# A change to a kernel

A Trainium2 kernel in raw Bass. Each change is traced through the code before it is run; then its result is given, and at the end why.

## The inputs

From the reference program:

~~~python
D_MODEL = 1024
BATCH = 1
SEQ = 256
DEPTH = 2
EPS = 1e-6
HEAD_DIM = 64
Q_BLOCK = 128
LRU_WIDTH = 512
LRU_BLOCKS = 8
LRU_BLOCK = LRU_WIDTH // LRU_BLOCKS
CONV_WIDTH = 4
LRU_C = 8.0
NSA_HEADS = 8
NSA_KV_GROUPS = 2
NSA_HPG = NSA_HEADS // NSA_KV_GROUPS
CMP_LEN = 32
CMP_STRIDE = 16
CMP_HIDDEN = 128
SLC_LEN = 64
SLC_TOPN = 8
WIN = 512
FORCE_SCORE = 1e4
DSA_HEADS = 16
DSA_KV_HEADS = 2
DSA_HPG = DSA_HEADS // DSA_KV_HEADS
IDX_HEADS = 8
IDX_DIM = 64
IDX_TOPK_MAX = 256
D_FF = -(-8 * D_MODEL // (3 * 256)) * 256
NSA_Q = NSA_HEADS * HEAD_DIM
NSA_KV = NSA_KV_GROUPS * HEAD_DIM
IN0_SIZES = (LRU_WIDTH, LRU_WIDTH, NSA_Q, NSA_KV, NSA_KV, NSA_KV, NSA_KV, NSA_KV, NSA_KV, NSA_HEADS * 3)
IN0 = sum(IN0_SIZES)
MIX0 = LRU_WIDTH + NSA_Q
IN1_SIZES = (DSA_HEADS * HEAD_DIM, DSA_KV_HEADS * HEAD_DIM, DSA_KV_HEADS * HEAD_DIM, IDX_HEADS * IDX_DIM, IDX_DIM, IDX_HEADS)
IN1 = sum(IN1_SIZES)
MIX1 = DSA_HEADS * HEAD_DIM
CTX_LEN = 256
GRID_W = 64
SGU_HEADS = 4
def setup_inputs(seed=0):
    out = dict(first_inputs(seed))
    for name, value in second_inputs(seed + 1).items():
        if name != "x":
            out[name + "_2"] = value
    return out
def setup_inputs(seed=0):
    import zlib
    import numpy as np
    out = dict(_drawn_inputs(seed))
    spreads = {}
    factors = {'l0_norm_mix': 3.662,
     'l0_norm_ffn': 3.116,
     'l0_mod_b': 3.351,
     'l0_conv_b': 5.316,
     'l0_lru_ba': 8.0,
     'l0_lru_bx': 8.0,
     'l0_cmp_pe_k': 6.521,
     'l0_cmp_w1_k': 2.673,
     'l1_norm_mix': 3.104,
     'l1_norm_ffn': 3.239,
     'l1_mod_b': 3.961,
     'ctx_2': 3.563,
     'b_ada_2': 4.067,
     'sgu_norm_2': 8.0,
     'b_sgu_2': 8.0,
     'q_lora_norm_2': 8.0,
     'kv_lora_norm_2': 8.0,
     'q_norm_2': 8.0,
     'k_norm_2': 8.0}
    for name, (base, spread) in spreads.items():
        noise = np.random.default_rng([zlib.crc32(name.encode()), seed]).standard_normal(out[name].shape)
        drawn = base * np.exp(spread * noise) if base else spread * noise
        out[name] = __import__('jax').numpy.asarray(drawn.astype(out[name].dtype))
    for name, factor in factors.items():
        out[name] = (out[name] * factor).astype(out[name].dtype)
    return out
~~~

## The kernel

This version passes the check below. Parts that the changes do not touch are left out, as marked.

~~~python
from contextlib import ExitStack
import numpy as np
import concourse.bass as bass
from concourse import mybir
F32 = mybir.dt.float32
ACT = mybir.ActivationFunctionType
ALU = mybir.AluOpType
X = mybir.AxisListType.X
P = 128
D = 1024
DC = D // P
T = 256
# ... lines 13 to 20 left out
LRU = 512
LC = LRU // P
# ... lines 23 to 61 left out
def ada_after(extra):
    out, step = {}, -1
    for key in ffn_pieces(0, extra):
        step += key[0] == "wg"
        if key[0] == "ada":
            f = min(4 * step + 3, FC - 1)
# ... lines 68 to 71 left out
ADA_AT = {
    "start": ada(0, 0, 4),
    "lru": ada(0, 4, 8),
    "attention0": ada(0, 8, 12) + ada(1, 0, 4),
# ... lines 76 to 80 left out
def weight_pieces():
    out = list(ADA_AT["start"])
    out += [("in0", s) for s in (1, 0, 2, 3, 4)]
    out += [("lru",), ("cmp",)] + ADA_AT["lru"] + ADA_AT["attention0"]
    out += [("out", 0, 0), ("out", 0, 1)]
    out += ffn_pieces(0, ADA_AT["ffn0"]) + ADA_AT["norm1"]
    out += [("in1", s) for s in range(4)] + ADA_AT["attention1"] + [("out", 1, 0), ("out", 1, 1)]
    out += ffn_pieces(1, ADA_AT["ffn1"])
# ... lines 89 to 98 left out
def program(nc, A):
    ctx = ExitStack()
    with ctx:
# ... lines 102 to 105 left out
        ring = sb("ring", SLOTS * SLOT)
# ... lines 107 to 153 left out
        n_dma = {"lru": 4, "cmp": 2, "mla": 4, "moe": GE, "out": 1}
# ... lines 155 to 167 left out
        slots_released = sem("slots_released")
# ... lines 169 to 172 left out
        pe_to_dve, dve_read = sem("pe_to_dve"), sem("dve_read")
        pe_to_act, act_read = sem("pe_to_act"), sem("act_read")
        pe_phase, act_phase, dve_phase = sem("pe_phase"), sem("act_phase"), sem("dve_phase")
        dve_chain, act_chain = sem("dve_chain"), sem("act_chain")
        dve_made_for_pe, act_made_for_pe = sem("dve_made_for_pe"), sem("act_made_for_pe")
        dve_made_for_act, act_made_for_dve = sem("dve_made_for_act"), sem("act_made_for_dve")
# ... lines 179 to 191 left out
        class Arena:
            def __init__(self, at=0):
                self.at = at
            def take(self, *shape):
# ... lines 196 to 203 left out
                elif len(shape) == 3:
# ... lines 205 to 214 left out
        lam = small[:, 64:84]
        a0 = Arena(2304)
        axp = a0.take(LC, T + 3)
        xc = a0.take(LC, T)
        gg = a0.take(LC, T)
        rr = a0.take(LC, T)
        ii = a0.take(LC, T)
        aa = a0.take(LC, T)
        th = a0.take(LC, T)
# ... lines 224 to 227 left out
        ft = [a0.take(CMP_STRIDE, 2, NBLK) for _ in range(2)]
# ... lines 229 to 250 left out
        yT = v3(scr, 0, DC, T)
# ... lines 252 to 283 left out
        xsT = [am.take(DC, NE * CAP) for _ in range(2)]
        ys = [am.take(NG, D) for _ in range(2)]
        xs = [am.take(DC, P) for _ in range(2)]
        hid = [brow[:, s * 512:(s + 1) * 512] for s in range(2)]
        hidT = [am.take(4, P) for _ in range(2)]
# ... lines 289 to 303 left out
        def source(key):
# ... lines 305 to 317 left out
            if kind == "lru":
# ... lines 319 to 364 left out
        def _(sp):
# ... lines 366 to 369 left out
            for t, names in enumerate(VEC_NAMES):
                o = 0
                for n in names:
# ... lines 373 to 376 left out
                    elif len(a.shape) == 2:
# ... lines 378 to 400 left out
            while k < len(pieces):
                key = pieces[k]
                if key[0] == "moe":
                    layer, per = key[1], 12
                    with sp.Fori(0, NG) as g:
                        for m in range(per):
                            _, _, kind, _, s = pieces[k + m]
# ... lines 408 to 447 left out
        def _(pe):
            n = {"dve": 0, "act": 0, "columns_read": 0, "jobs_read": 0, "piece": 0, "phase": 0, "ln": 0, "unit": 0, "ada": 0, "gu": 0,
                 "squares": 0, "h": 0, "turned": 0, "from_act": 0, "from_dve": 0}
            ada_log = []
            owed = []
            def mm(out, lhsT, rhs, start=True, stop=True, signal=None):
# ... lines 454 to 456 left out
                elif owed:
# ... lines 458 to 466 left out
            def barrier():
                n["phase"] += 1
                pe.drain().then_inc(pe_phase, 1)
# ... lines 470 to 474 left out
            def from_act():
                n["from_act"] += 1
                pe.wait_ge(act_made_for_pe, n["from_act"])
# ... lines 478 to 498 left out
            def release():
                owed.append(1)
            def settle():
                while owed:
                    owed.pop(0)
                    pe.drain().then_inc(slots_released, 1)
# ... lines 505 to 528 left out
            def ada_columns():
                k = n["ada"] - 1
                matrix, s = ada_log[-1]
                lo, m = (0, 1) if matrix < 2 else (1, 2)
                pe.wait_ge(ada_copied, k + 1)
                if k >= 1:
                    pe.wait_ge(ada_read, k)
                for j in range(4):
                    mm(banks[3][:, j * m:(j + 1) * m], brow[:, (k % 2) * 512 + j * P:(k % 2) * 512 + (j + 1) * P],
                       selector[:, lo:lo + m], signal=ada_cols if j == 3 else None)
            def ada_pieces(keys, turn_last=True):
                for key in keys:
                    w = use(key).rearrange("p (c n) -> p c n", c=DC)
                    k = n["ada"]
                    if k >= 1:
                        pe.wait_ge(ada_copied, k)
                    if n["act"] > n["jobs_read"]:
                        pe.wait_ge(act_read, n["act"])
                        n["jobs_read"] = n["act"]
                    for c in range(DC):
                        j = c % 4
                        mm(banks[2][32 * j:32 * j + 32, :], csil[:, c, :], w[:, c, :], start=(c < 4),
                           stop=(c >= 4), signal=ada_rows if c == DC - 1 else None)
                    release()
                    if n["ada"] > n["turned"]:
                        ada_columns()
                        n["turned"] += 1
                    n["ada"] += 1
                    ada_log.append(key[1:])
                if turn_last and n["ada"] > n["turned"]:
                    ada_columns()
                    n["turned"] += 1
            def accumulate(out_bank0, lhs, rhs, first, last):
# ... lines 562 to 570 left out
            def out_proj(keys, y):
                for half, key in enumerate(keys):
# ... lines 573 to 576 left out
                    release()
            def ffn(layer, extra):
                keys = ffn_pieces(layer, extra)
                steps = -(-F // 512)
                def down(f, wdp, k, rel):
                    pe.wait_ge(act_ready, f_base + f + 1)
                    accumulate(4, wdp[:, k, :], actT[:, f % 4, :], f == 0, f == FC - 1)
                    if rel:
                        release()
                f_base = n["gu"]
                at = 0
                for s in range(steps):
# ... lines 589 to 591 left out
                    for k in range(nf):
# ... lines 593 to 596 left out
                        elif f == 0:
# ... lines 598 to 611 left out
                    release()
                    release()
# ... lines 614 to 616 left out
                    while at < len(keys) and keys[at][0] == "ada":
                        mods_.append(keys[at])
                        at += 1
                    ada_pieces(mods_, s == steps - 1)
                n["gu"] += FC
                settle()
            def attention(N, S, V, n_blocks, pt_, pr_, fill=()):
                u0 = n["unit"]
                for i in range(N + 3):
                    if i < N:
                        u = u0 + i
                        if u >= 2:
                            pe.wait_ge(exp_done, u - 1)
                        S(i, banks[4 + u % 2])
                    if 2 <= i < N + 2:
                        u = u0 + i - 2
                        pe.wait_ge(probs_ready, u + 1)
                        if u >= 2:
                            pe.wait_ge(turned_copied, u - 1)
                        nb = n_blocks(i - 2)
                        for b in range(nb):
                            turn(banks[6 + u % 2][:, b * P:(b + 1) * P],
                                 pr_[:, u % 2, b * P:(b + 1) * P], turned if b == nb - 1 else None)
                    if i >= 3:
                        u = u0 + i - 3
                        pe.wait_ge(turned_copied, u + 1)
                        V(i - 3, pt_[:, u % 2, :])
                    if fill and i % 2 == 1 and i // 2 < len(fill):
                        ada_pieces([fill[i // 2]], i // 2 == len(fill) - 1)
                n["unit"] += N
# ... lines 647 to 662 left out
            from_act()
            ada_pieces(ADA_AT["start"])
# ... lines 665 to 668 left out
            for m in range(LC):
                b = bank_for_dve()
                to_T(b[:, 0:T], w, m * P, P, signal=pe_to_dve)
            release()
            w = use(("in0", 0)).rearrange("p (c n) -> p c n", c=DC)
            for m in range(LC):
                b = bank_for_act()
                to_T(b[:, 0:T], w, m * P, P, signal=pe_to_act)
            release()
# ... lines 678 to 681 left out
            release()
# ... lines 683 to 693 left out
            release()
# ... lines 695 to 703 left out
            release()
            wl = use(("lru",))
            wax = wl[:, 0:512].rearrange("p (i a j) -> p i a j", i=2, a=LC)
            for m in range(LC):
                b = bank_for_act()
                from_dve()
                for i in range(2):
                    for h in range(2):
                        lo = h * HD
                        mm(b[lo:lo + HD, i * T:(i + 1) * T], wax[lo:lo + HD, i, m, :],
                           xc[lo:lo + HD, m, :], start=True, stop=True,
                           signal=pe_to_act if i and h else None)
            b = bank_for_act()
            w = use(("cmp",)).rearrange("p (i c n) -> p i c n", i=2, c=CMP_STRIDE)
            for kv in range(2):
                from_dve()
                for c in range(CMP_STRIDE):
# ... lines 721 to 726 stand in the diff
            for g in range(2):
                mm(b[g * HD:(g + 1) * HD, 0:NBLK], w2[:, 0, :], h1[:, 0, g, :])
            for j in range(4):
                for g in range(2):
                    mm(b[32 * j:32 * j + NBLK, 64 + g * HD:64 + (g + 1) * HD],
                       h1[:, 1, g, :], w2[:, 1, :],
                       signal=pe_to_dve if j == 3 and g else None)
            for _ in range(2):
                release()
            from_dve()
            for t in range(NT):
                for g in range(2):
                    b = bank_for_dve()
                    mm(b[:, 0:P], ident, cmp_mask[:, t, 0:P], start=True, stop=False)
                    for c in range(4):
# ... lines 742 to 747 stand in the diff
                for i in range(2):
                    turn(b[:, i * P:(i + 1) * P],
                         pc[:, t, 4 * i:4 * i + 4, :].rearrange("p a b -> p (a b)"),
                         pe_to_dve if i else None)
            from_dve()
# ... lines 753 to 763 left out
            def V(i, ptu):
# ... lines 765 to 768 left out
                o = bank[0][lo:lo + HD, 0:P]
                h = 4 * g + c
                mm(o, vc[32 * c:32 * c + NBLK, g, :],
                   pcT[32 * c:32 * c + NBLK, g, qt * P:(qt + 1) * P], start=True, stop=False)
                for s, vt in enumerate((vs0, vw0)):
                    for k in range(nb):
# ... lines 775 to 781 stand in the diff
            settle()
            norm(hT)
            ffn(0, ADA_AT["ffn0"])
            norm(hT)
            ada_pieces(ADA_AT["norm1"])
            for c in range(DC):
# ... lines 788 to 792 left out
            release()
            release()
# ... lines 795 to 813 left out
            release()
            release()
# ... lines 816 to 848 left out
            attention(len(units1), S1, V1, lambda i: 2 * (units1[i][0] + 1), pt1, pr1, ADA_AT["attention1"])
            mixed()
            out_proj([("out", 1, 0), ("out", 1, 1)], yT)
            settle()
            norm(hT)
            ffn(1, ADA_AT["ffn1"])
            norm(hT, False)
            def mixers(layer, stream):
# ... lines 857 to 867 left out
                if full_:
# ... lines 869 to 871 left out
                    release()
                release()
                from_act()
# ... lines 875 to 879 left out
                if full_:
# ... lines 881 to 887 left out
                    release()
# ... lines 889 to 938 left out
                from_act()
                head_sums(ksq, lambda c: lsq[:, 3, :])
                if not full_:
                    spread_keys_rms()
                    release()
                    settle()
                    return
                from_act()
# ... lines 947 to 995 left out
                release()
                release()
                attention(len(units2), S2, V2, lambda i: nk // P, pt2, pr2)
                mixed()
                out_proj([("out2", layer, 0), ("out2", layer, 1)], yT)
                settle()
            def route(layer, stream):
# ... lines 1003 to 1027 left out
                from_act()
# ... lines 1029 to 1041 left out
            def experts(layer, streams):
# ... lines 1043 to 1049 left out
                with pe.Fori(0, NG) as g:
# ... lines 1051 to 1070 left out
                    pe.drain().then_inc(gu_done, 1)
# ... lines 1072 to 1093 left out
                    pe.drain().then_inc(y_ready, 1)
# ... lines 1095 to 1114 left out
        def _(act):
            n = {"act": 0, "phase": 0, "ln": 0, "chain": 0, "gu": 0, "unit": 0, "from_dve": 0,
                 "x": 0, "xn": 0, "ada": 0, "from_pe": 0}
            def barrier():
                n["phase"] += 1
                act.drain().then_inc(act_phase, 1)
                act.wait_ge(pe_phase, n["phase"])
                act.wait_ge(dve_phase, n["phase"])
            def link(ins):
                n["chain"] += 1
                ins.then_inc(act_chain, 1)
                act.wait_ge(act_chain, n["chain"])
# ... lines 1127 to 1131 left out
            def from_dve():
                n["from_dve"] += 1
                act.wait_ge(dve_made_for_act, n["from_dve"])
            def preload(function):
                nc.scalar.activation(small[:, 118:119], ones[:, 0:1], function)
            def norm(src, dst, xn_, B, std_, sq, chunks=True, scale=None):
# ... lines 1138 to 1147 left out
                for c in range(DC if B else 0):
                    n["xn"] += 1
                    act.wait_ge(xn_ready, n["xn"])
                    nc.scalar.activation(dst[:, c, :], xn_[:, c, :], ACT.Identity, bias=B(c),
                                         scale=scale(c) if scale else 1.0).then_inc(h_ready, 1)
            def ada_pieces(count):
                for _ in range(count):
                    k = n["ada"]
                    n["ada"] += 1
                    act.wait_ge(ada_rows, k + 1)
                    if k >= 2:
                        act.wait_ge(ada_cols, k - 1)
                    nc.scalar.copy(brow[:, (k % 2) * 512:(k % 2 + 1) * 512], banks[2][:, :])\
                        .then_inc(ada_copied, 1)
            def ffn(extra):
                at = ada_after(extra)
                preload(ACT.Silu)
                for f in range(FC):
# ... lines 1166 to 1172 left out
                    ada_pieces(at.get(f, 0))
            def attention(N, segs, pr_, pt_, scale, nb_of, sums, negs, fill=0):
                u0 = n["unit"]
                scale_of = scale if callable(scale) else lambda i: scale
                preload(ACT.Exp)
                for i in range(N + 2):
                    if i >= 2:
                        u = u0 + i - 2
                        nb = nb_of(i - 2)
                        act.wait_ge(turned, u + 1)
                        nc.scalar.copy(pt_[:, u % 2, 0:nb * P], banks[6 + u % 2][:, 0:nb * P])\
                            .then_inc(turned_copied, 1)
                    if i < N:
                        u = u0 + i
                        nb = nb_of(i)
                        nk = nb * P // segs
                        act.wait_ge(negmax_ready, u + 1)
                        for s in range(segs):
                            ins = nc.scalar.activation(
                                pr_[:, u % 2, s * nk:(s + 1) * nk], banks[4 + u % 2][:, s * nk:(s + 1) * nk],
                                ACT.Exp, bias=negs[:, (u % 2) * 2 + s:(u % 2) * 2 + s + 1],
                                scale=scale_of(i),
                                accum_out=sums[:, (u % 2) * 2 + s:(u % 2) * 2 + s + 1])
                        ins.then_inc(exp_done, 1)
                    if i % 2 == 1 and i // 2 < fill:
                        ada_pieces(1)
                n["unit"] += N
            negs, sums = small[:, 84:88], small[:, 88:92]
# ... lines 1201 to 1205 left out
            link(nc.scalar.activation(lam[:, 0:4], vec("l0_lru_lambda", 0, 4), ACT.Abs))
            link(nc.scalar.activation(lam[:, 4:8], lam[:, 0:4], ACT.Exp, scale=-1.0))
            nc.scalar.activation(lam[:, 8:12], lam[:, 4:8], ACT.Ln, bias=1.0).then_inc(act_made_for_dve, 1)
            ada_pieces(len(ADA_AT["start"]))
            from_dve()
            norm(xT, hT, xn, lambda c: mod(0, 0, c), std, hT, False)
            for m in range(LC):
                b = job()
                nc.scalar.activation(gg[:, m, :], b[:, 0:T], ACT.Gelu_apprx_tanh).then_inc(act_read, 1)
# ... lines 1215 to 1225 left out
            b = job()
            nc.scalar.activation(gts.rearrange("p t h k -> p (t h k)"), b[:, 0:48], ACT.Sigmoid)\
                .then_inc(act_read, 1)
            for m in range(LC):
                b = job()
                nc.scalar.activation(rr[:, m, :], b[:, 0:T], ACT.Sigmoid, bias=vec("l0_lru_ba", m))
# ... lines 1232 to 1254 stand in the diff
            ffn(ADA_AT["ffn0"])
            norm(xT, hT, xn, lambda c: mod(1, 0, c), std, hT)
            ada_pieces(len(ADA_AT["norm1"]))
            for m in range(1, 8, 2):
                b = job()
# ... lines 1260 to 1266 left out
            for t in range(NT):
                for m in range(4):
# ... lines 1269 to 1272 left out
                    nc.scalar.activation(rel[:, k % 2, :], b[:, :], ACT.Relu, scale=HD ** -0.5)\
                        .then_inc(act_read, 1)
                    act.drain().then_inc(act_made_for_dve, 1)
            units1 = dsa_units()
            attention(len(units1), 2, pr1, pt1, HD ** -0.5, lambda i: 2 * (units1[i][0] + 1), sums, negs,
                      len(ADA_AT["attention1"]))
            norm(xT, hT, xn, lambda c: mod(1, 3, c), std, hT)
            ffn(ADA_AT["ffn1"])
            norm(xT, xT, xn, None, std, hT)
            def mixers(layer, stream):
# ... lines 1283 to 1295 left out
                act.drain().then_inc(act_made_for_pe, 1)
                from_dve()
                nc.scalar.activation(lrs, lrs, ACT.Sqrt).then_inc(act_made_for_dve, 1)
                ms = small[:, 112:114]
                if full_:
# ... lines 1301 to 1310 left out
                    act.drain().then_inc(act_made_for_dve, 1)
                from_pe()
                for g in range(2):
                    b = banks[6 + g][:, :].rearrange("p (c t) -> p c t", c=2)
                    nc.scalar.activation(ksq[:, g], b, ACT.Square)
                    nc.scalar.activation(kTn[:, g::2, T * stream:T * stream + T], b, ACT.Identity,
                                         scale=vec("k_nope", layer))
                act.drain().then_inc(act_made_for_pe, 1)
# ... lines 1319 to 1321 left out
                if full_:
                    from_pe()
                    for g in range(2):
                        b = banks[4 + g][:, :].rearrange("p (c t) -> p c t", c=2)
                        nc.scalar.activation(qsq[:, g], b, ACT.Square)
                        nc.scalar.activation(qTn[:, g::2, :], b, ACT.Identity, scale=vec("q_nope", layer))
# ... lines 1328 to 1330 left out
                    nc.scalar.activation(qraw if stream else qTr, b, ACT.Identity,
                                         scale=vec("q_rope", layer)).then_inc(act_read, 1)
                    act.drain().then_inc(act_made_for_pe, 1)
# ... lines 1334 to 1337 left out
                act.drain().then_inc(act_made_for_dve, 1)
                if full_:
                    from_dve()
                    nc.scalar.activation(rqs, rqs, ACT.Sqrt).then_inc(act_made_for_dve, 1)
                    units2 = mla_units()
                    nk = 2 * T if stream else T
                    attention(len(units2), 1, pr2, pt2, lambda i: rqs[:, i:i + 1], lambda i: nk // P, sums,
                              negs)
            def route(layer, stream):
# ... lines 1347 to 1355 left out
                act.drain().then_inc(act_made_for_pe, 1)
                from_dve()
                nc.scalar.activation(small[:, 128:128 + NT * NE], small[:, 128:128 + NT * NE], ACT.Exp)\
                    .then_inc(act_made_for_dve, 1)
                for c in range(1, DC, 2):
                    b = job()
                    nc.scalar.activation(xsT[stream][:, c, :], b[:, :], ACT.Identity, scale=ac(8, c),
# ... lines 1363 to 1391 left out
        def _(dve):
            n = {"dve": 0, "phase": 0, "ln": 0, "chain": 0, "gu": 0, "unit": 0, "from_act": 0, "acc": 0,
                 "ada": 0, "index": 0, "from_pe": 0}
            def barrier():
                n["phase"] += 1
                dve.drain().then_inc(dve_phase, 1)
                dve.wait_ge(pe_phase, n["phase"])
                dve.wait_ge(act_phase, n["phase"])
            def link(ins):
                n["chain"] += 1
                ins.then_inc(dve_chain, 1)
                dve.wait_ge(dve_chain, n["chain"])
# ... lines 1404 to 1408 left out
            def from_act():
                n["from_act"] += 1
                dve.wait_ge(act_made_for_dve, n["from_act"])
            tt, ts_, stt = nc.vector.tensor_tensor, nc.vector.tensor_scalar, nc.vector.scalar_tensor_tensor
            def bc(ap, axis, shape):
                return ap.unsqueeze(axis).to_broadcast(shape)
            def norm(src, dst, xn_, std_, A_=None):
# ... lines 1416 to 1418 left out
                ts_(std_, b[:, 0:T], 1.0 / D, EPS, ALU.mult, ALU.add).then_inc(var_ready, 1)
# ... lines 1420 to 1422 left out
                for c in range(DC):
                    if A_ is None:
                        ins = tt(xn_[:, c, :], src[:, c, :], std_, ALU.mult)
                    else:
                        ins = stt(xn_[:, c, :], src[:, c, :], A_(c), std_, ALU.mult, ALU.mult)
                    if dst is not None:
                        ins.then_inc(xn_ready, 1)
            def residual(dst, gate, normed=True):
                for c in range(DC):
# ... lines 1432 to 1434 left out
                    ins = stt(dst[:, c, :], banks[4 + c // 2][:, (c % 2) * T:(c % 2 + 1) * T], gate(c),
                              dst[:, c, :], ALU.mult, ALU.add)
                    if normed:
                        ins.then_inc(x_ready, 1)
            def ada_pieces(keys):
                for _, matrix, s in keys:
                    n["ada"] += 1
                    dve.wait_ge(ada_cols, n["ada"])
                    if matrix < 2:
                        src, dst = banks[3][:, 0:4], mods[:, MODO[matrix] + 4 * s:MODO[matrix] + 4 * s + 4]
                        bias = vec(f"l{matrix}_mod_b", 4 * s, 4)
                    else:
                        src = banks[3][:, 0:8].rearrange("p (a b) -> p a b", b=2)
                        o = MODO[matrix] + 8 * s
                        dst = mods[:, o:o + 8].rearrange("p (a b) -> p a b", b=2)
                        bias = bc(vec("b_ada_2", (matrix - 2) * 48 + 4 * s, 4), 2, [P, 4, 2])
                    tt(dst, src, bias, ALU.add).then_inc(ada_read, 1)
                dve.wait_ge(ada_read, n["ada"])
            def scale_cols(i, matrix, seg, cond=0, gain=None):
                s = mod(matrix, seg, 0, 8, cond)
                if gain is None:
                    return ts_(ac(i, 0, 8), s, 1.0, None, ALU.add)
                return stt(ac(i, 0, 8), s, 1.0, vec(gain, 0, 8), ALU.add, ALU.mult)
            def ffn(extra):
                at, done = ada_after(extra), 0
                for f in range(FC):
# ... lines 1461 to 1463 left out
                    tt(actT[:, f % 4, :], sil[:, k % 2, :], banks[k % 2][:, T:2 * T], ALU.mult)\
                        .then_inc(act_ready, 1)
                    if f in at:
                        upto = done + at[f]
                        end = upto if f == FC - 1 else upto - 1
                        ada_pieces(extra[n_ada[0]:end])
                        n_ada[0] = end
# ... lines 1471 to 1477 stand in the diff
                    if i < N:
                        u = u0 + i
                        nk = nb_of(i) * P // segs
                        dve.wait_ge(scores_ready, u + 1)
                        ng = negs[:, (u % 2) * 2:(u % 2) * 2 + segs]
                        link(nc.vector.tensor_reduce(
                            ng, banks[4 + u % 2][:, 0:segs * nk].rearrange("p (s k) -> p s k", s=segs),
                            X, ALU.max))
                        if callable(scale):
                            ts_(ng, ng, scale(i), None, ALU.mult).then_inc(negmax_ready, 1)
                        else:
                            ts_(ng, ng, FLOOR, -scale, ALU.max, ALU.mult).then_inc(negmax_ready, 1)
                    if 1 <= i <= N:
                        u = u0 + i - 1
                        nk = nb_of(i - 1) * P // segs
                        dve.wait_ge(exp_done, u + 1)
                        sm = sums[:, (u % 2) * 2:(u % 2) * 2 + segs]
                        r = rs[:, (u % 2) * 2:(u % 2) * 2 + segs]
                        link(ts_(r, sm, 1e-30, None, ALU.max))
                        link(nc.vector.reciprocal(r, r))
                        if gate is not None:
                            link(tt(r, r, gate(i - 1), ALU.mult))
                        for s in range(segs):
# ... lines 1501 to 1506 stand in the diff
                    if fill and i % 2 == 1 and 1 <= i // 2 < len(fill):
                        ada_pieces([fill[i // 2 - 1]])
                        if i // 2 == len(fill) - 1:
                            ada_pieces([fill[-1]])
                n["unit"] += N
            negs, sums = small[:, 84:88], small[:, 88:92]
# ... lines 1513 to 1520 left out
            nc.vector.tensor_reduce(selector[:, 0:3], ident.rearrange("p (j i) -> p i j", j=4)[:, 0:3, :],
                                    X, ALU.add)
            dve.drain().then_inc(dve_made_for_pe, 1)
# ... lines 1524 to 1533 left out
            dve.drain().then_inc(dve_made_for_act, 1)
            from_act()
            link(ts_(lam[:, 12:16], vec("l0_lru_lambda", 0, 4), -1.0, 0.0, ALU.mult, ALU.max))
            e_, l_, s_ = lam[:, 4:8], lam[:, 8:12], lam[:, 12:16]
            w1, w2, w3 = small[:, 100:104], small[:, 104:108], small[:, 108:112]
            link(ts_(w1, e_, 1.0, None, ALU.add))
            link(ts_(w1, w1, 1.0, None, ALU.subtract))
            link(ts_(w2, w1, 0.0, None, ALU.is_equal))
            link(tt(w1, w1, w2, ALU.add))
            link(nc.vector.reciprocal(w1, w1))
            link(tt(w1, w1, e_, ALU.mult))
            link(tt(w1, w1, l_, ALU.mult))
            link(tt(w3, w2, e_, ALU.mult))
            link(tt(w1, w1, w3, ALU.add))
            link(tt(s_, s_, w1, ALU.add))
            link(ts_(lam[:, 16:20], s_, 8.0, None, ALU.mult))
            link(ts_(s_, s_, -8.0, None, ALU.mult))
            ada_pieces(ADA_AT["start"])
            link(scale_cols(0, 0, 1, gain="l0_norm_mix"))
            dve.drain().then_inc(dve_made_for_act, 1)
            norm(xT, hT, xn, std, lambda c: ac(0, c))
            link(nc.vector.memset(axp[:, :, 0:3], 0.0))
            for m in range(LC):
# ... lines 1557 to 1559 left out
                link(ts_(xc[:, m, :], axp[:, m, 0:T], vec("l0_conv_w", m), vec("l0_conv_b", m),
                         ALU.mult, ALU.add))
                for k in range(1, 4):
                    ins = stt(xc[:, m, :], axp[:, m, k:k + T], vec("l0_conv_w", 4 * k + m), xc[:, m, :],
                              ALU.mult, ALU.add)
# ... lines 1565 to 1567 left out
            for kv in range(2):
                b = job()
                src = b[:, :].rearrange("p (g b l) -> p g l b", g=2, l=CMP_STRIDE)
                for odd in range(2):
                    lo = slice(odd * HD, (odd + 1) * HD)
                    for g in range(2):
                        for hf in range(2):
                            pos = peT[lo, kv * 32 + hf * 16 + odd:kv * 32 + hf * 16 + 16:2]
                            ins = tt(ft[kv][lo, 8 * hf:8 * hf + 8, g, :], src[lo, g, odd::2, hf:hf + NBLK],
# ... lines 1577 to 1585 stand in the diff
                ins = nc.vector.tensor_copy(vc[32 * j:32 * j + NBLK],
                                            b[32 * j:32 * j + NBLK, 64:192].rearrange("p (g d) -> p g d", g=2))
# ... lines 1588 to 1604 stand in the diff
                    b = job()
                    s3 = b[:, 0:P].rearrange("p (h k) -> p h k", h=4)
                    mg = mx[:, 4 * g:4 * g + 4]
                    link(nc.vector.tensor_reduce(mg, s3, X, ALU.max))
                    link(ts_(mg, mg, FLOOR, None, ALU.max))
                    tt(pc[:, t, 4 * g:4 * g + 4, :], s3, bc(mg, 2, [P, 4, 32]), ALU.subtract)\
                        .then_inc(dve_read, 1)
                dve.drain().then_inc(dve_made_for_act, 1)
                from_act()
                link(nc.vector.tensor_reduce(sm8, pc[:, t], X, ALU.add))
                link(ts_(sm8, sm8, 1e-30, None, ALU.max))
# ... lines 1616 to 1621 stand in the diff
                                      b[:, 0:256].rearrange("p (a b) -> p a b", a=2)).then_inc(dve_read, 1)
            dve.drain().then_inc(dve_made_for_pe, 1)
            units = nsa_units()
            def V0(i, b):
                qt, c, g = units[i]
                nc.vector.tensor_copy(yT[:, 4 + c, qt * P:(qt + 1) * P], b[:, 0:P]).then_inc(dve_read, 1)
# ... lines 1628 to 1636 stand in the diff
            ffn(ADA_AT["ffn0"])
            link(scale_cols(2, 1, 1, gain="l1_norm_mix"))
            link(scale_cols(3, 1, 4, gain="l1_norm_ffn"))
            residual(xT, lambda c: mod(0, 5, c))
            norm(xT, hT, xn, std, lambda c: ac(2, c))
            ada_pieces(ADA_AT["norm1"])
# ... lines 1643 to 1656 left out
            for t in range(NT):
                for m in range(4):
                    k = t * 4 + m
                    from_act()
                    for i in range(2):
# ... lines 1662 to 1666 left out
                        else:
                            ins = stt(idx[:, t, :], r, wi[:, t, h:h + 1], idx[:, t, :], ALU.mult, ALU.add)
# ... lines 1669 to 1672 left out
                link(tt(idx[:, t, nk - P:nk], idx[:, t, nk - P:nk], causal, ALU.add))
# ... lines 1674 to 1681 left out
                tt(sel[:, t, nk - P:nk], sel[:, t, nk - P:nk], causal, ALU.add).then_inc(dve_made_for_pe, 1)
            units1 = dsa_units()
            def V1(i, b):
                qt, cp, g = units1[i]
                nc.vector.tensor_copy(yT[:, 2 * cp:2 * cp + 2, qt * P:(qt + 1) * P],
                                      b[:, 0:2 * P].rearrange("p (s t) -> p s t", s=2)).then_inc(dve_read, 1)
            attention(len(units1), 2, pr1, HD ** -0.5, lambda i: 2 * (units1[i][0] + 1), sums, negs, None,
                      V1, 2, ADA_AT["attention1"])
            residual(xT, lambda c: mod(1, 2, c))
            norm(xT, hT, xn, std, lambda c: ac(3, c))
            ffn(ADA_AT["ffn1"])
            residual(xT, lambda c: mod(1, 5, c))
            norm(xT, None, xT, std, lambda c: vec("final_norm", c))
            def mixers(layer, stream):
# ... lines 1696 to 1699 left out
                dve.drain().then_inc(dve_made_for_act, 1)
# ... lines 1701 to 1706 left out
                if full_:
                    ts_(lrs[:, 0, :], banks[6][:, 0:T], 1.0 / 256, EPS, ALU.mult, ALU.add)
                else:
                    nc.vector.memset(lrs[:, 0, :], 1.0)
                ts_(lrs[:, 1, :], banks[6][:, T:2 * T], 1.0 / P, EPS, ALU.mult, ALU.add)
                dve.drain().then_inc(dve_made_for_act, 1)
                from_act()
                link(nc.vector.reciprocal(lrs, lrs))
                if full_:
                    for c in range(2):
                        stt(cqT[:, c, :], banks[4][:, c * T:(c + 1) * T], vec("q_lora_norm_2", 2 * layer + c),
                            lrs[:, 0, :], ALU.mult, ALU.mult)
                stt(cqT[:, 2, :], banks[5][:, 0:T], vec("kv_lora_norm_2", layer), lrs[:, 1, :],
                    ALU.mult, ALU.mult)
                ts_(krg, banks[5][:, T:2 * T], vec("k_rope", layer), None, ALU.mult)
                dve.drain().then_inc(dve_made_for_pe, 1)
# ... lines 1723 to 1727 left out
                if stream:
                    b = job()
                    tt(ra[:, 0, :], krg, cos, ALU.mult)
                    tt(rb[:, 0, :], b[:, 0:T], sin, ALU.mult).then_inc(dve_read, 1)
                    dve.drain().then_inc(dve_chain, 1)
                    n["chain"] += 1
                    dve.wait_ge(dve_chain, n["chain"])
                    tt(krg, ra[:, 0, :], rb[:, 0, :], ALU.add)
                ms = small[:, 112:114]
                if full_:
                    from_act()
                    ts_(ms, ms, 1.0 / 256, EPS, ALU.mult, ALU.add)
                b = job()
                ts_(rk, b[:, 0:T], 1.0 / QKD, EPS, ALU.mult, ALU.add).then_inc(dve_read, 1)
                dve.drain().then_inc(dve_made_for_act, 1)
                if full_:
                    b = job()
                    ts_(rq, b[:, 0:T], 1.0 / QKD, EPS, ALU.mult, ALU.add).then_inc(dve_read, 1)
                    dve.wait_ge(dve_read, n["dve"])
                    dve.drain().then_inc(dve_made_for_pe, 1)
# ... lines 1748 to 1751 left out
                from_act()
                nc.vector.reciprocal(rk, rk).then_inc(dve_made_for_pe, 1)
                if full_:
                    link(nc.vector.reciprocal(ms, ms))
                    dve.wait_ge(row_loads, 16 * (2 + 5 * (layer + 1)))
                    for t in range(NT):
                        stt(vg[:, t, :], vg[:, t, :], ms[:, t:t + 1], sgu_gain, ALU.mult, ALU.mult)
                    dve.drain().then_inc(dve_made_for_pe, 1)
# ... lines 1760 to 1763 left out
                    dve.drain().then_inc(dve_made_for_act, 1)
                keys = slice(T * stream, T * stream + T)
                for g in range(2):
                    b = job()
                    spread = b[:, :].rearrange("p (c t) -> p c t", c=2)
                    tt(kTn[:, g::2, keys], kTn[:, g::2, keys], spread, ALU.mult)
                    half = slice(g * HD, (g + 1) * HD)
                    tt(kTr[half, :, keys], bc(krg[half], 1, [HD, 2, T]), spread[half], ALU.mult)\
# ... lines 1772 to 1774 left out
                from_act()
# ... lines 1776 to 1778 left out
                if stream:
                    link(tt(ra, qraw, bc(cos, 1, [P, 2, T]), ALU.mult))
                dve.drain().then_inc(dve_made_for_pe, 1)
                b = job()
                sg = qrsq.rearrange("p c (t q) -> p c t q", t=NT)
                for c in range(2):
                    ins = tt(sg[:, c], b[:, c * T:(c + 1) * T].rearrange("p (t q) -> p t q", t=NT),
                             bc(sgu_bias[:, c, :], 1, [P, NT, P]), ALU.add)
                ins.then_inc(dve_read, 1)
                dve.drain().then_inc(dve_chain, 1)
                n["chain"] += 1
                dve.wait_ge(dve_chain, n["chain"])
                tt(yT[:, 0:2, :], qrsq, uT, ALU.mult)
                if stream:
                    b = job()
                    bv = b[:, :].rearrange("p (c t) -> p c t", c=2)
                    tt(rb, bv, bc(sin, 1, [P, 2, T]), ALU.mult).then_inc(dve_read, 1)
                    dve.wait_ge(dve_read, n["dve"])
                    tt(qTr, ra, rb, ALU.add)
                dve.drain().then_inc(dve_made_for_pe, 1)
                for c in range(2):
                    b = job()
                    nc.vector.tensor_copy(yT[:, 2 + c, :], b[:, 0:T]).then_inc(dve_read, 1)
                units2 = mla_units()
                nk = 2 * T if stream else T
                def V2(i, b):
                    qt, h = units2[i]
                    nc.vector.tensor_copy(yT[:, 4 + h, qt * P:(qt + 1) * P], b[:, 0:P]).then_inc(dve_read, 1)
                attention(len(units2), 1, pr2, lambda i: neg_rqs[:, i:i + 1], lambda i: nk // P, sums, negs,
                          None, V2, 1)
                residual(src, lambda c: mod(2 + layer, 2, c, 1, cond), False)
            def route(layer, stream):
# ... lines 1811 to 1813 left out
                dve.drain().then_inc(dve_made_for_act, 1)
# ... lines 1815 to 1821 left out
                tt(aff, lg, bc(m2, 2, [P, NT, NE]), ALU.subtract).then_inc(dve_read, 1)
                dve.drain().then_inc(dve_made_for_act, 1)
                from_act()
                link(nc.vector.tensor_reduce(m2, aff, X, ALU.add))
                link(nc.vector.reciprocal(m2, m2))
                tt(aff, aff, bc(m2, 2, [P, NT, NE]), ALU.mult).then_inc(dve_made_for_pe, 1)
# ... lines 1828 to 1838 left out
                link(nc.vector.tensor_tensor_scan(prow, arow, zrow, 0.0, ALU.add, ALU.add))
                tt(prow, prow, arow, ALU.mult).then_inc(dve_made_for_pe, 1)
                b = job()
                nc.vector.tensor_copy(small[:, 160:192], b[:, 0:32]).then_inc(dve_read, 1)
                dve.drain().then_inc(dve_chain, 1)
                n["chain"] += 1
                dve.wait_ge(dve_chain, n["chain"])
                for t in range(NT):
                    one = pm[:, t, :].rearrange("p (e s) -> p e s", e=NE)
                    wtd = pg[:, t, :].rearrange("p (e s) -> p e s", e=NE)
                    link(tt(one, bc(iota1, 1, [P, NE, CAP]), bc(place[:, t, :], 2, [P, NE, CAP]),
                            ALU.is_equal))
                    ins = tt(wtd, one, bc(aff[:, t, :], 2, [P, NE, CAP]), ALU.mult)
                ins.then_inc(dve_made_for_pe, 1)
                for c in range(0, DC, 2):
                    b = job()
                    ts_(xsT[stream][:, c, :], b[:, :], ac(8, c), mod(2 + layer, 3, c, 1, cond),
                        ALU.mult, ALU.add).then_inc(dve_read, 1)
# ... lines 1857 to 1861 left out
            def experts(layer, streams):
# ... lines 1863 to 1865 left out
                if layer == 0:
                    dve.drain().then_inc(y_read, 1)
                with dve.Fori(0, NG) as g:
                    for i, s in enumerate(streams):
                        dve.wait_ge(hid_silu, g * ns + (base_s + i + 1))
                        tt(hid[s], hid[s], banks[2 * s + 1][:, :], ALU.mult).then_inc(hid_ready, 1)
# ... lines 1872 to 1951 left out
~~~

## The check

Each version is built for the chip and then run in the instruction-level simulator with its race detector on. The run must end, and the outputs must be finite and agree with the reference within bounds. A version can fail by a data race, a semaphore race, a deadlock, NaN or inf, wrong values, a read of memory that it has not written, or a refusal by the build. The simulator fills memory that was never written with NaN and refuses most reads of bytes that still belong to an earlier tile.

## Change 1, to the kernel above

~~~diff
--- before.py
+++ after.py
@@ -721,6 +721,7 @@
                     mm(b[:, kv * 32:kv * 32 + 2 * NBLK], w[:, kv, c, :],
                        ft[kv][:, c].rearrange("p g b -> p (g b)"), start=(c == 0),
                        stop=(c == CMP_STRIDE - 1), signal=pe_to_act if kv and c == CMP_STRIDE - 1 else None)
+            ada_pieces(ADA_AT["lru"][:2])
             w2 = wl[:, 512:640].rearrange("p (i d) -> p i d", i=2)
             from_act()
             b = bank_for_dve()
@@ -742,6 +743,7 @@
                         mm(b[:, c * 32:c * 32 + NBLK], q0[g * HD:(g + 1) * HD, c, t * P:(t + 1) * P],
                            kc[g * HD:(g + 1) * HD, 0:NBLK], start=False, stop=True,
                            signal=pe_to_dve if c == 3 else None)
+            ada_pieces(ADA_AT["lru"][2:])
             for t in range(NT):
                 b = bank_for_dve()
                 from_dve()
@@ -775,7 +777,6 @@
                         last = s == 1 and k == nb - 1
                         mm(o, vt[:, k, lo:lo + HD], ptu[:, (s * nb + k) * P:(s * nb + k + 1) * P],
                            start=False, stop=last, signal=pe_to_dve if last and g else None)
-            ada_pieces(ADA_AT["lru"])
             attention(len(units), S, V, lambda i: 2 * (units[i][0] + 1), pt, pr, ADA_AT["attention0"])
             mixed()
             out_proj([("out", 0, 0), ("out", 0, 1)], yT)
@@ -1232,23 +1233,25 @@
                 nc.scalar.activation(ii[:, m, :], b[:, T:2 * T], ACT.Sigmoid, bias=vec("l0_lru_bx", m))\
                     .then_inc(act_read, 1)
             act.wait_ge(act_read, n["act"])
-            for m in range(LC):
-                nc.scalar.activation(aa[:, m, :], rr[:, m, :], ACT.Exp, scale=lam[:, 12 + m:13 + m])
-                ins = nc.scalar.activation(th[:, m, :], rr[:, m, :], ACT.Tanh, scale=lam[:, 16 + m:17 + m])
-            ins.then_inc(act_made_for_dve, 1)
             b = job()
             for kv in range(2):
                 ins = nc.scalar.activation(h1[:, kv], b[:, kv * 32:kv * 32 + 2 * NBLK].rearrange(
                     "p (g b) -> p g b", g=2), ACT.Gelu_apprx_tanh)
             ins.then_inc(act_read, 1)
             act.drain().then_inc(act_made_for_pe, 1)
+            ada_pieces(2)
+            for m in range(LC):
+                nc.scalar.activation(aa[:, m, :], rr[:, m, :], ACT.Exp, scale=lam[:, 12 + m:13 + m])
+            for m in range(LC):
+                nc.scalar.activation(th[:, m, :], rr[:, m, :], ACT.Tanh, scale=lam[:, 16 + m:17 + m])
+            act.drain().then_inc(act_made_for_dve, 1)
             from_dve()
             nc.scalar.activation(th, th, ACT.Sqrt).then_inc(act_made_for_dve, 1)
             for t in range(NT):
                 from_dve()
                 nc.scalar.activation(pc[:, t], pc[:, t], ACT.Exp, scale=HD ** -0.5).then_inc(act_made_for_dve, 1)
+                ada_pieces(1)
             units = nsa_units()
-            ada_pieces(len(ADA_AT["lru"]))
             attention(len(units), 2, pr, pt, HD ** -0.5, lambda i: 2 * (units[i][0] + 1), sums, negs,
                       len(ADA_AT["attention0"]))
             norm(xT, hT, xn, lambda c: mod(0, 3, c), std, hT)
@@ -1471,7 +1474,8 @@
                         done = upto
                 n_ada[0] = 0
             n_ada = [0]
-            def attention(N, segs, pr_, scale, nb_of, sums, negs, gate, V, every, fill=()):
+            def attention(N, segs, pr_, scale, nb_of, sums, negs, gate, V, every, fill=(),
+                          between=None):
                 u0 = n["unit"]
                 rs = small[:, 94:98]
                 for i in range(N + 3):
@@ -1501,6 +1505,8 @@
                             p_ = pr_[:, u % 2, s * nk:(s + 1) * nk]
                             ins = ts_(p_, p_, r[:, s:s + 1], None, ALU.mult)
                         ins.then_inc(probs_ready, 1)
+                    if between and i % 2:
+                        between(i // 2)
                     if i >= 3 and (i - 3) % every == every - 1:
                         b = job()
                         V(i - 3, b)
@@ -1577,9 +1583,7 @@
                                      bc(pos, 2, [HD, 8, NBLK]), ALU.add)
                 ins.then_inc(dve_read, 1)
                 dve.drain().then_inc(dve_made_for_pe, 1)
-            from_act()
-            link(tt(rr, aa, aa, ALU.mult))
-            stt(th, rr, 1.0, th, ALU.add, ALU.mult).then_inc(dve_made_for_act, 1)
+            ada_pieces(ADA_AT["lru"][:2])
             b = job()
             nc.vector.tensor_copy(kc[:, 0:NBLK], b[:, 0:NBLK])
             for j in range(4):
@@ -1588,17 +1592,21 @@
             ins.then_inc(dve_read, 1)
             dve.drain().then_inc(dve_made_for_pe, 1)
             from_act()
-            nc.vector.memset(th[:, :, 0:1], 1.0)
-            link(tt(ii, ii, xc, ALU.mult))
-            dve.drain().then_inc(dve_chain, 1)
-            n["chain"] += 1
-            dve.wait_ge(dve_chain, n["chain"])
-            link(tt(ii, ii, th, ALU.mult))
-            for m in range(LC):
-                ins = nc.vector.tensor_tensor_scan(xc[:, m, :], aa[:, m, :], ii[:, m, :], 0.0,
-                                                   ALU.mult, ALU.add)
-                link(ins)
-            link(tt(yT[:, 0:4, :], xc, gg, ALU.mult))
+            link(tt(rr, aa, aa, ALU.mult))
+            stt(th, rr, 1.0, th, ALU.add, ALU.mult).then_inc(dve_made_for_act, 1)
+            from_act()
+            def recurrence(step):
+                if step == 0:
+                    nc.vector.memset(th[:, :, 0:1], 1.0)
+                    link(tt(ii, ii, xc, ALU.mult))
+                elif step == 1:
+                    link(tt(ii, ii, th, ALU.mult))
+                elif step < 6:
+                    m = step - 2
+                    link(nc.vector.tensor_tensor_scan(xc[:, m, :], aa[:, m, :], ii[:, m, :], 0.0,
+                                                      ALU.mult, ALU.add))
+                elif step == 6:
+                    link(tt(yT[:, 0:4, :], xc, gg, ALU.mult))
             mx, sm8 = small[:, 100:108], small[:, 108:116]
             for t in range(NT):
                 for g in range(2):
@@ -1616,6 +1624,7 @@
                 link(nc.vector.reciprocal(sm8, sm8))
                 link(tt(sm8, sm8, gts[:, t, :, 0], ALU.mult))
                 tt(pc[:, t], pc[:, t], bc(sm8, 2, [P, 8, 32]), ALU.mult).then_inc(dve_made_for_pe, 1)
+            ada_pieces(ADA_AT["lru"][2:])
             for t in range(NT):
                 b = job()
                 nc.vector.tensor_copy(pcT[:, :, t * P:(t + 1) * P],
@@ -1628,9 +1637,8 @@
             def gate0(i):
                 qt, c, g = units[i]
                 return gts[:, qt, 4 * g + c, 1:3]
-            ada_pieces(ADA_AT["lru"])
             attention(len(units), 2, pr, HD ** -0.5, lambda i: 2 * (units[i][0] + 1), sums, negs, gate0,
-                      V0, 2, ADA_AT["attention0"])
+                      V0, 2, ADA_AT["attention0"], recurrence)
             link(scale_cols(1, 0, 4, gain="l0_norm_ffn"))
             residual(xT, lambda c: mod(0, 2, c))
             norm(xT, hT, xn, std, lambda c: ac(1, c))
~~~

### Trace

1. The diff, hunk by hunk.
- PE: `ada_pieces(ADA_AT["lru"][:2])` enters after the compression matmuls and before `w2 = wl[:, 512:640]`. It uses ring slots, `banks[2]`, `banks[3]` and `slots_released`.
- PE: `ada_pieces(ADA_AT["lru"][2:])` enters after the compressed scores, and the old call before attention goes.
- ACT: the compression gelu into `h1` moves ahead of Exp/Tanh on `rr`. `ada_pieces(2)` follows it. Exp and Tanh run in two loops, closed by a drain that increments `act_made_for_dve`. One `ada_pieces(1)` follows each `pc` Exp.
- DVE: attention gains `between`. `ada_pieces` is split two and two. The `rr`/`th` work moves after the `kc`/`vc` copies. The LRU scan becomes `recurrence(step)`, called at odd `i` of attention.

2. Signals between ACT and DVE. `act_made_for_dve` increments in ACT order: lam, aa/th, Sqrt, pc t=0, pc t=1. DVE's `from_act()` calls come in the order lam, before `link(tt(rr, aa, aa...))`, after the `stt`, then one per t. The counts and meanings match. `dve_made_for_act` from the `stt` is met by ACT's `from_dve()` before Sqrt. The new `act.drain()` covers every Exp and Tanh.

3. Is there a cycle in the first two ada pieces? Start holds 4 pieces, so k=4. PE waits `ada_copied >= 4`, already met, then `act_read >= n["act"]`, which includes the compression job. ACT reads that job before its `ada_pieces(2)`, so it closes. PE issues the rows of k=4, then k=5 needs `ada_copied >= 5`. ACT's copy of k=4 needs `ada_rows >= 5` and `ada_cols >= 3`, both reachable. `ada_columns` for k=4 needs `ada_read >= 4`, done. For k=5 it needs `ada_copied >= 6` and `ada_read >= 5`. DVE's new call precedes its `kc` job and delivers that. No cycle.

4. The second two. PE finishes both t of scores, then does k=6 after `ada_copied >= 6`. ACT after Exp t=0 waits `ada_rows >= 7`. DVE meanwhile reads the t=1 scores without ACT, so the PE score jobs can finish. PE's k=7 rows need `ada_copied >= 7`. ACT copies k=6, does Exp t=1, then copies k=7. DVE reaches `ada_pieces([2:])` after its t loop and supplies `ada_read` 7 for the last columns. This closes too. Fill pieces then start at k=8 on all three engines.

5. Recurrence trips. Two query tiles, four c and two g give 16 units, so `i` runs 0 to 18 and odd `i` gives steps 0 to 8. Step 0 at i=1, step 1 at i=3, the scans at i=5, 7, 9, 11 and the yT product at i=13. Steps 7 and 8 do nothing. Is the unlinked memset of `th` ordered before step 1? The following `link(tt(ii, ii, xc...))` is later on the same strict FIFO Vector queue and is waited on. The kernel's own `probs_ready` likewise lets the last of two writes stand for both. The Trainium skill does not give a completion order for two Vector instructions explicitly, so this is a lesser residual question. Step 6 completes before attention ends. V0 writes only yT columns 4 and up, disjoint from 0:4. Whether `pr`, `pt` overlay `aa`, `ii`, `xc` or `gg` is decided by left-out lines.

6. Ring order. `weight_pieces` lists start (4), in0 (5), lru, cmp, then the four ada pieces. Indices: lru 9, cmp 10, ada 11 to 14. PE uses them as lru, cmp, ada 11, ada 12, so the use order still matches the load order.

7. Release order. The ring has one counter: `owed.append(1)` carries no slot number, and each debt adds 1 to `slots_released`. So the n-th increment frees the n-th piece. Before the compression part, PE released all nine start and in0 pieces, so the counter's debts total 9. The releases of lru and cmp are the `for _ in range(2): release()` placed after the `w2` matmuls. In the old code the ada pieces came after that pair.

8. Now the new order is run by hand. Piece ada 11 calls `release()` after its rows: debt 10. No columns follow, since `n["ada"]` equals `n["turned"]` at 4. The next matmuls are the first rows of ada 12, without a signal, where `mm`'s `elif owed:` branch can pay the debt. `slots_released` reaches 10, which by order means lru, index 9, is free. Then ada 12 calls `release()`: debt 11, paid in the column matmuls, meaning cmp is free.

9. Is the lru slot really finished then? `w2 = wl[:, 512:640]` is a view of that slot, taken after the ada call. Its readers `mm(b[g * HD:...], w2[:, 0, :], h1[:, 0, g, :])` and `mm(..., h1[:, 1, g, :], w2[:, 1, :])` come later still, behind `from_act()`. So the counter says free while eight-plus matmuls that read columns 512:640 are unissued. cmp is different: its last matmul has issued before the release, so freeing it is harmless.

10. Does anything else hold SP back from the slot? The exact wait in the SP loop is left out, as is SLOTS. The only printed release signal is `slots_released`, a plain count. Piece 9 + SLOTS exists for any plausible ring, as many ada, out and ffn pieces follow. An ada piece fills `(c n)` with 8 by 512 columns, which includes columns 512:640. SP runs ahead by design, so its DMA may begin once the count reaches 10. Neither `h1` nor the `from_act()` wait orders SP behind the `w2` reads. The later pair of releases comes after those reads but pays for pieces 11 and 12, which is too late.

11. Weighing. The semaphore chains and the bank use close where printed. The overlays in the recurrence remain unseen. The premature release is structural: an SP DMA write into the lru slot and PE reads of `w2` have no ordering between them. The detector should report this before output values are compared. The forecast is a data race on the ring slot holding `w2`.

Verdict before the run: it fails with a data race (chance of passing: 8 in 100).

### Result

The version failed with a data race.

~~~text
RaceCondition: Single-core race (core 0)
READ(ring) without proper synchronization with prior op WRITE(ring) that updates slot_loaded3 to 96, but this READ only waited on slot_loaded3 >= 80. The prior op is SDMA packets on HWDGE queue of SP (qSPDynamicHW) engines 0,1,2,3,4,5,6,7,8,9,10,11,12,13,14,15 (#49 on engine 0).
Prior Instruction I-113 :  SP DMACopy wait:S[slots_released]>=10 out=[dt.float32@ring_set+12288:[[24576, 128], [512, 8], [1, 512]]] in=[dt.float32@in_l0_mod_w_set+4096:[[6144, 128], [786432, 8], [1, 512]]] queue=qSPDynamicHW mode=Copy oob_is_err=True cce_op=AluOpType.bypass single_packet=False ant_dge_precooked=True  update:S[slot_loaded3]+=16
Current Instruction I-1186 :  PE Matmult wait:S[dve_read]>=15 out=[dt.float32@bank0_set:[[512, 64], [1, 15]]] in=[dt.float32@scr_set+12540:[[19456, 128], [1, 15]], dt.float32@ring_set+12800:[[24576, 128], [1, 64]]] start_tensor_calc=True stop_tensor_calc=True tile_size=(128, 64) tile_position=(0, 0) 
~~~

## Trying a fix

Steps 7 to 10 found it: the message's `slots_released` >= 10 is DMA I-113's wait. `slot_loaded3` reaches 80 with lru and 96 with that DMA, and `ring_set+12800` is `w2`. A repair must put ada debts after the lru and cmp pair.

~~~diff
--- before.py
+++ after.py
@@ -722,5 +722,4 @@
                        ft[kv][:, c].rearrange("p g b -> p (g b)"), start=(c == 0),
                        stop=(c == CMP_STRIDE - 1), signal=pe_to_act if kv and c == CMP_STRIDE - 1 else None)
-            ada_pieces(ADA_AT["lru"][:2])
             w2 = wl[:, 512:640].rearrange("p (i d) -> p i d", i=2)
             from_act()
@@ -735,4 +734,5 @@
             for _ in range(2):
                 release()
+            ada_pieces(ADA_AT["lru"][:2])
             from_dve()
             for t in range(NT):
~~~

Debts 10 and 11 are now paid by ada row matmuls issued after every `w2` read, so the refill of the lru slot waits for them. ACT already copies these pieces after `h1`, and DVE takes their columns before the `kc` job; neither blocks the `w2` matmuls, so no cycle appears. The remaining risk is the recurrence inside attention: `pr` or `pt` may overlay `aa`, `ii`, `xc` or `gg` in left-out lines. Passing is more likely than not. Chance of passing: 82 in 100.

The patched version passed the check.

The run confirms that the patch cures the fault, in the simulator only, as the patched version was not run on a chip. It moves one call and keeps the rest of change 1. "A repair must put ada debts after the lru and cmp pair" is too strict: debts are alike, and only the tenth increment has to follow the `w2` reads. That ada row matmuls pay debts 10 and 11 rests on left-out lines of `mm`.

## Why change 1 failed

The deciding rule is the code's own: `slots_released` only counts, so its n-th increment frees the n-th piece, whichever `release()` supplied it. Before the change, the `lru` release preceded the releases of the four `ADA_AT["lru"]` pieces and stood after the `w2` matmuls.

A chip could be harmed too: by the Trainium skill's pages DMA and PE are ordered only by semaphores, so `w2` could be overwritten by modulation weights. How often is not known.

The trace in hindsight. The forecast was right. Steps 7 to 9 decided it: nine earlier releases, the early ada release as the tenth, and `w2` still unread.

The result settles step 10's doubts about SP's wait and the ring size: the ring has six slots, and index 15, the first `attention0` piece, takes the slot of `lru`. Step 8's payment inside `mm` and step 5's 16 units rested on left-out lines. The code behind step 5's doubts about the memset and the overlays is unchanged in the patched version, which the simulator accepted; that says nothing about a chip.

To carry over. When work that releases ring slots through one shared counter, or a read of such a slot, is moved, recount which piece each increment frees and check that every read of that piece comes earlier.
